# A change to a kernel

A Trainium2 kernel in raw Bass. Each change is traced through the code before it is run; then its result is given, and at the end why.

## The inputs

From the reference program:

~~~python
D_MODEL = 1024
BATCH = 1
SEQ = 256
DEPTH = 1
DEC_BATCH = 8
DEC_SEQ = 1
PAST_LEN = 2048
PAGE_SIZE = 128
CONV_CH = 384
CONV_WIDTH = 31
DIL_GROUPS = ((128, 1), (512, 4), (2048, 16))
DIL_HPG = 4
DIL_HEAD_DIM = 32
DIL_HEADS = 12
DIL_WIDTH = 384
MOBA_HEADS = 4
MOBA_HEAD_DIM = 64
MOBA_WIDTH = 256
MOBA_BLOCK = 256
MOBA_TOP_K = 3
MOBA_Q_CHUNK = 32
FF_HIDDEN = 4 * D_MODEL
N_BRANCH = 3
REL_BUCKETS = 32
REL_MAX_EXACT = 16
REL_MAX_DIST = 2048
N_ATT_HEADS = DIL_HEADS + MOBA_HEADS
NORM_EPS = 1e-6
IN_COLS = 2 * CONV_CH + 3 * DIL_WIDTH + 3 * MOBA_WIDTH + N_BRANCH * D_MODEL
kernel_name = 'gated_parallel_conv_dilated_moba_decoder_step'
F32 = jnp.float32
~~~

The reference program's inputs, by name, type and shape:

~~~text
x_prompt: float32 [1, 256, 1024]
x_sample: float32 [8, 1, 1024]
state_conv: float32 [1, 8, 30, 384]
state_dil_k0: float32 [1, 8, 128, 4, 32]
state_dil_v0: float32 [1, 8, 128, 4, 32]
state_dil_k1: float32 [1, 8, 512, 4, 32]
state_dil_v1: float32 [1, 8, 512, 4, 32]
state_dil_k2: float32 [1, 8, 2048, 4, 32]
state_dil_v2: float32 [1, 8, 2048, 4, 32]
cache_k: float32 [1, 160, 128, 4, 64]
cache_v: float32 [1, 160, 128, 4, 64]
page_table: int32 [8, 16]
rel_bias: float32 [32, 16]
norm_mix_g: float32 [1, 1024]
w_in: float32 [1, 1024, 5760]
b_gate: float32 [1, 3072]
conv_w: float32 [1, 31, 384]
conv_b: float32 [1, 384]
conv_ln_g: float32 [1, 384]
conv_ln_b: float32 [1, 384]
w_conv_out: float32 [1, 384, 1024]
dil_qn_g: float32 [1, 32]
dil_kn_g: float32 [1, 32]
w_dil_out: float32 [1, 128, 1024]
moba_qn_g: float32 [1, 64]
moba_kn_g: float32 [1, 64]
w_moba_out: float32 [1, 256, 1024]
w_out: float32 [1, 1024, 1024]
norm_ffn_g: float32 [1, 1024]
w_ff1: float32 [1, 1024, 4096]
w_ff2: float32 [1, 4096, 1024]
~~~

## The kernel

This version passes the check below. Parts that the changes do not touch are left out, as marked.

~~~python
from contextlib import ExitStack
import concourse.bass as bass
import numpy as np
from concourse import mybir
F32 = mybir.dt.float32
F32R = mybir.dt.float32r
I32 = mybir.dt.int32
U32 = mybir.dt.uint32
ALU = mybir.AluOpType
ACT = mybir.ActivationFunctionType
AX = mybir.AxisListType
P = 128
D = 1024
KD = D // P
SEQ, NS = 256, 8
T = SEQ + NS
C, KC, TAPS = 384, 3, 31
HALO = TAPS - 1
GROUPS = ((128, 1), (512, 4), (2048, 16))
NG, HPG, DH = 3, 4, 32
MH, ME, MW = 4, 64, 256
PAST, PAGE, BLOCK, TOPK = 2048, 128, 256, 3
NB = PAST // BLOCK
ROWS = 16
FF = 4 * D
FT = FF // P
BUCKETS, EXACT, MAXD = 32, 16, 2048
EPS = 1e-6
NEG = -1e30
TW = SEQ + P - 1
# ... lines 31 to 37 stand in the diff
Q_UNITS = [0, 1, 6, 7, 8]
QK = [0, 1, 2, 3, 6, 7, 8, 9, 10, 11]
BATCHES = [(0, 1), (2, 3), (4, 5, 6), (7, 8, 9)]
BATCH = [b for b, qs in enumerate(BATCHES) for _ in qs]
# ... lines 42 to 44 left out
for _k, _w in (("ident", P), ("eps", 1), ("sub8", 1), ("ones", P), ("sum32", DH), ("sum64", DH),
# ... lines 46 to 54 left out
for _k, _w in (("g_mix", KD), ("g_ffn", KD), ("b_gate", 3 * KD), ("conv_w", KC * TAPS), ("conv_b", KC),
# ... lines 56 to 64 left out
def shape_constants():
# ... lines 66 to 70 left out
    put("ident", np.eye(P))
# ... lines 72 to 87 left out
    for m in range(TW):
        d = 255 - m
        hot[bucket(d), OH_TOE + m] = 1.0
        for g, (w, dil) in enumerate(GROUPS):
            if d < 0 or d % dil or d > w:
# ... lines 93 to 98 left out
    for g, (w, dil) in enumerate(GROUPS):
        for i in range(P):
            hot[g * BUCKETS + bucket((P - i) * dil), OH_DIL + i] = 1.0
# ... lines 102 to 105 left out
def build_layer(nc, A, O):
    base = -(-nc.sbuf_base // 32) * 32
    room = nc.sbuf_usable_end - base
    scratch = nc.dram_tensor("bias_rows", [16, TW], F32).ap()
    with ExitStack() as ctx:
# ... lines 111 to 119 left out
            return t
        def sem(name):
            return ctx.enter_context(nc.semaphore(name))
        xT = sb("xT", [P, KD, T])
# ... lines 124 to 129 stand in the diff
        rawlo = [sb(f"rawlo{s}", [P, 3 * D], F32R, at=raw_at + s * 3 * D * 4) for s in range(3)]
        acts_at = place[0]
        acts = [sb(f"acts{k}", [P, KD, T], F32R) for k in range(2)]
        whi = [sb(f"whi{s}", [P, KD, P], F32R) for s in range(WR)]
# ... lines 134 to 141 left out
        uext = sb("uext", [P, KC, HALO + SEQ])
        usx = sb("usx", [P, KC, NS, TAPS])
# ... lines 144 to 150 left out
        scv = sb("scv", [NS * HALO // 2, 2, C], at=el_at + 2 * 640 * 4)
        unat = sb("unat", [HALO, C], at=el_at + 2048 * 4)
# ... lines 153 to 155 left out
        kv = [sb(f"kv{s}", [P, ROWS * MW]) for s in range(2)]
        kv.append(sb("kv2", [P, ROWS * MW], at=gates_at))
        stk = sb("stk", [P, NG, NS, P], at=gates_at + 4 * T * 4)
        stv = sb("stv", [P, NG, NS, P], at=kv_at)
        spread_at = place[0]
        stdc = sb("stdc", [3 * DH, 2, T])
        q2 = sb("q2", [2 * DH, 640], F32R)
# ... lines 163 to 167 left out
        tabm = sb("tabm", [P, 4 * MH + NG * HPG])
        bias = sb("bias", [P, 92])
        ptab = sb("ptab", [P, NS], I32)
        pidx = sb("pidx", [P, NS], I32)
        sm = sb("sm", [P, NS, ROWS * MH])
        sdp = sb("sd", [P, NG * 32 + DH - HPG])
        sd = sdp[:, 0:NG * 32]
        vo = sb("vo", [P, MW])
        vod = sb("vod", [P, MW])
        pnd = sb("pnd", [P, NG, NS])
        pnm = sb("pnm", [P, 2, NS])
        rnd = sb("rnd", [P, NG * NS, HPG])
# ... lines 180 to 193 left out
        t1 = sb("t1", [P, NG, 32])
# ... lines 195 to 204 left out
        ws = [[sb(f"ws{k}_{s}", [P, KD, P], F32R) for s in range(4)] for k in range(2)]
# ... lines 206 to 213 left out
        ps = ctx.enter_context(nc.psum_tensor("ps", [P, 8, 512], F32))
# ... lines 215 to 218 left out
        ident, ones = cst("ident"), cst("ones")
        ps_l = ps[:, 4:8, :].rearrange("p a b -> p (a b)")
        first_in, const_in, page_in, hot_in, small_in, state_in = (sem(n) for n in (
            "first_in", "const_in", "page_in", "hot_in", "small_in", "state_in"))
        unit_in = [sem(f"unit_in{u}") for u in range(3)]
        x_in = [sem(f"x_in{t}") for t in range(3)]
        w_in = [sem(f"w_in{s}") for s in range(3)]
        wo_in = [sem(f"wo_in{s}") for s in range(2)]
# ... lines 227 to 238 stand in the diff
        m_sum, inv_ready = sem("m_sum"), sem("inv_ready")
        z_done, z_evac = sem("z_done"), sem("z_evac")
        sq_ready, ms_done, std_done, qn_done = sem("sq_ready"), sem("ms_done"), sem("std_done"), sem("qn_done")
        rstd_done, expanded = sem("rstd_done"), sem("expanded")
        q2_clear, q2_hi, q_split, pick_ready = sem("q2_clear"), sem("q2_hi"), sem("q_split"), sem("pick_ready")
        nat_done, nat_evac = sem("nat_done"), sem("nat_evac")
        qb_done, prod_done, kred_done = sem("qb_done"), sem("prod_done"), sem("kred_done")
        padded, u_ready, conv_done, tap_ready = sem("padded"), sem("u_ready"), sem("conv_done"), sem("tap_ready")
        conv_step = [sem(f"conv_step{c}") for c in range(KC)]
        dve = sem("dve_step")
        new_prod, new_ready, new_dot, new_read = sem("new_prod"), sem("new_ready"), sem("new_dot"), sem("new_read")
        rows_placed, route_ready, route_dot, sel_ready, sel_turned, selT_ready, sel_spread, sel_read = (sem(n) for n in (
            "rows_placed", "route_ready", "route_dot", "sel_ready", "sel_turned", "selT_ready", "sel_spread", "sel_read"))
        mc_ready, mc_turned, dg_ready, max_spread, sub_ready, exp_done, sum_ready, den_dot, den_read = (
            sem(n) for n in ("mc_ready", "mc_turned", "dg_ready", "max_spread", "sub_ready", "exp_done",
                             "sum_ready", "den_dot", "den_read"))
        pvd_done, pvm_done, so_ready = sem("pvd_done"), sem("pvm_done"), sem("so_ready")
        vo_ready, vt_done, vod_ready, vd_turned, smz_clear = (sem(n) for n in (
            "vo_ready", "vt_done", "vod_ready", "vd_turned", "smz_clear"))
        mean_done, xc_ready, csq_ready, var_done, cstd, cy_ready, cyn, csg, cact_ready = (sem(n) for n in (
            "mean_done", "xc_ready", "csq_ready", "var_done", "cstd", "cy_ready", "cyn", "csg", "cact_ready"))
        score_done, l_read, l_ready, p_exp, p_ready, pt_done, pt_evac, o_done, o_evac = (sem(n) for n in (
            "score_done", "l_read", "l_ready", "p_exp", "p_ready", "pt_done", "pt_evac", "o_done", "o_evac"))
        gate_ready, br_done, br_read, m_ready = sem("gate_ready"), sem("br_done"), sem("br_read"), sem("m_ready")
        wo_done, x1_ready, x1_squared, x1_added, x1_summed, x1_std = (sem(n) for n in (
            "wo_done", "x1_ready", "x1_squared", "x1_added", "x1_summed", "x1_std"))
        h_hi, h_lo = sem("h_hi"), sem("h_lo")
        hi_ready, lo_ready, ff_done, bank_free = (sem(n) for n in (
            "hi_ready", "lo_ready", "ff_done", "bank_free"))
        ahi_ready, ra_ready, a_ready = sem("ahi_ready"), sem("ra_ready"), sem("a_ready")
        y_added, y_turned, y_evac = sem("y_added"), sem("y_turned"), sem("y_evac")
# ... lines 270 to 286 left out
        NAT = ([("q", U_MQ + t, 384 + P * t) for t in range(2)] + [("k", U_MK + t, 384 + P * t) for t in range(2)]
# ... lines 288 to 291 left out
        IT_SK, IT_V, ITEMS = NS, NS + 1, 2 * NS + 1
        SLOT = [0, 1, 2, 0, 1, 2, 0, 1] + [2] + [0, 1, 0, 1, 0, 1, 1, 0]
        kv_parts = [1] * 8 + [3] + [1] * 8
        kv_arrived = [16 * sum(kv_parts[k] for k in range(s + 1) if SLOT[k] == SLOT[s]) for s in range(ITEMS)]
        SPREAD_BANK = [4, 4, 5, 5] * 2 + [6, 4, 5, 6, 4, 5, 6, 4]
        SPREAD_WAITS = [0] * 4 + [2, 2, 4, 4] + [0, 6, 8, 9, 10, 11, 12, 13]
        NAT_AT = {3.5: (0, 1), 10: (2, 3), 11: (4,), 12: (5,), 15: (6, 7), 17: (8,), 18: (9,), 19: (10, 11),
# ... lines 299 to 317 stand in the diff
            if u < NU:
                part = raw3(u // 3, rawlo if low else raw)
            else:
# ... lines 321 to 336 left out
        def tap_buffer(k):
            return rx[:, 0:SEQ] if k % 3 == 2 else squ[:, k % 3, 0:SEQ]
# ... lines 339 to 348 left out
        def square(q):
            return rx[:, :] if q % 3 == 2 else squ[:, q % 3]
# ... lines 351 to 354 left out
        def load_bias(eng, b):
            w = SUB[b]
            rows = el[b % 2][:, :].rearrange("p (h g c) -> p h g c", g=4, c=w)
            for k, h in enumerate(HEADS[b]):
                src = bass.AP(scratch.tensor, h * TW + SEQ - w, [[1, P], [HPG * TW, 4], [1, w]])
                eng.dma_start(rows[:, k], src).then_inc(e_in[b % 2], 16)
        @block.sync
        def _(sp):
# ... lines 363 to 366 left out
            def load(c):
# ... lines 368 to 377 left out
                elif c < 15:
                    k = CHUNK_ORDER[c]
                    sp.dma_start(raw3(c), w_in_v[:, :, k * C:(k + 1) * C]).then_inc(w_in[c % 3], 16)
                elif c == BR0:
                    sp.dma_start(rawb(c), w_co).then_inc(w_in[c % 3], 16)
                elif c == BR1:
# ... lines 384 to 393 left out
            def copy_state(n):
                for g in (1, 2):
                    w = GROUPS[g][0]
                    for src, dst in ((state[g][0], state[g][2]), (state[g][1], state[g][3])):
                        a = src.rearrange("l n w h e -> (l n) (w h e)")[bass.ds(n, 1), P:w * P]
                        b = dst.rearrange("l n w h e -> (l n) (w h e)")[bass.ds(n, 1), 0:(w - 1) * P]
                        sp.dma_start(b, a).then_inc(copied, 16)
            for c in list(range(BR0)) + [BR1, BR0, WO0]:
                load(c)
                if c == 4:
# ... lines 404 to 409 stand in the diff
                        t0 = 0 if w > P else 1
                        for src, o in ((knat, O[f"dk{g}_p"]), (vnat, O[f"dv{g}_p"])):
                            sp.dma_start(o.rearrange("l b (t p) h e -> p (l b t) (h e)", p=P),
                                         src[:, t0:2, g * P:(g + 1) * P]).then_inc(stored, 16)
# ... lines 414 to 416 left out
                    for src, o in ((knat, O["k_p"]), (vnat, O["v_p"])):
                        sp.dma_start(o.rearrange("l b (t p) h e -> p (l b t) (h e)", p=P),
                                     src[:, :, 384:640]).then_inc(stored, 16)
# ... lines 420 to 422 left out
                if c == 11:
# ... lines 424 to 426 left out
                    sp.dma_start(o[:, HALO - 1, :], snat[:, 1280:1664]).then_inc(conv_stored, 16)
                    sp.dma_start(o[:, 0:HALO - 1, :],
                                 A["state_conv"].rearrange("l n t c -> (l n) t c")[:, 1:HALO, :]).then_inc(conv_stored, 16)
                    sp.wait_ge(stored, 16 * 16)
# ... lines 431 to 439 stand in the diff
                        sp.dma_start(stv[:, g], src[:, 0]).then_inc(sv_in, 16)
            load(NCH - 1)
            load(NCH - 2)
            def load_ff(i, s, second):
                if second:
                    c = i * 4 + s
                    src = w2_v[:, (s % 2) * 16:(s % 2) * 16 + 16, bass.ds(i * 256 + (s // 2) * P, P)]
                    sp.dma_start(fraw[s][:, :].rearrange("p (k n) -> p k n", n=P), src).then_inc(fw_in[s], 16)
                else:
                    src = w1_v[:, :, bass.ds(i * 1024 + s * 256, 256)]
                    sp.dma_start(fraw[s][:, :].rearrange("p (k n) -> p k n", n=256), src).then_inc(fw_in[s], 16)
            sp.wait_ge(br_done, KD)
            for s in range(4):
# ... lines 453 to 455 left out
                if s == 2:
                    for src, dst in ((state[0][0], state[0][2]), (state[0][1], state[0][3])):
                        a = src.rearrange("l n w h e -> (l n) (w h e)")[:, P:P * P]
# ... lines 459 to 469 left out
            def store_y(m):
                sp.wait_ge(y_evac, m + 1)
                sp.dma_start(yp[:, :, bass.ds(m * P, P)], ynat[:, bass.ds(m * 3, 2), :]).then_inc(y_stored, 16)
                sp.dma_start(ys[:, bass.ds(m * P, P)], ynat[0:NS, bass.ds(m * 3 + 2, 1), :].rearrange(
# ... lines 474 to 496 left out
        def _(pool):
# ... lines 498 to 503 left out
            for a in range(4):
                pool.dma_start(tabm[a * BUCKETS:(a + 1) * BUCKETS, a * MH:(a + 1) * MH],
                               A["rel_bias"][:, NG * HPG:]).then_inc(tab_in, 16)
# ... lines 507 to 515 stand in the diff
                n = s - IT_V
                if s == 2:
                    pool.wait_ge(x_turned, 5)
# ... lines 519 to 526 stand in the diff
                    pool.wait_ge(pvm_done, n - 1)
                elif n == 6:
# ... lines 529 to 543 stand in the diff
                                   ).then_inc(wlo_ready, 1)
            def new_products():
                pool.wait_ge(z_evac, U_B)
                pool.wait_ge(qn_done, len(QK))
# ... lines 548 to 550 left out
                a = pnd[:, :, :].rearrange("p g n -> p (g n)").unsqueeze(2).broadcast_to([P, NG * NS, HPG])
                b = cst("hmask").unsqueeze(1).broadcast_to([P, NG * NS, HPG])
# ... lines 553 to 556 left out
            def gate_sample():
                pool.wait_ge(z_evac, U_G)
                pool.tensor_tensor(usx[:, :, :, HALO], ca[:, :, SEQ:T], cb[:, :, SEQ:T], ALU.mult).then_inc(u_ready, 1)
            def gate_prompt(c):
                pool.tensor_tensor(uext[:, c, HALO:], ca[:, c, 0:SEQ], cb[:, c, 0:SEQ], ALU.mult).then_inc(u_ready, 1)
# ... lines 562 to 564 left out
                pool.tensor_tensor(ca[:, 2, 0:SEQ], ca[:, 2, 0:SEQ], tap_buffer(k), ALU.add).then_inc(conv_step[2], 1)
            for u in range(NU + KD):
                low(u)
                for k in ADD_AT.get(u, ()):
# ... lines 569 to 574 stand in the diff
                    pool.wait_ge(qb_done, 2 * NS)
                    pool.memset(smz[:, :, :], 0.0).then_inc(smz_clear, 1)
                if u == U_G + 3:
                    new_products()
                if u == U_G + 2:
                    gate_sample()
                    gate_prompt(0)
                if u == U_G + 3:
                    gate_prompt(1)
# ... lines 584 to 594 stand in the diff
                ins.then_inc(x_turned, 1)
                for t in range(2):
                    pe.wait_ge(x_in[t], 16)
                    for i in range(KD):
                        at = i % 2 * SEQ + t * P
                        ins = pe.transpose(ps[:, i // 2, at:at + P], xnat[:, t, i * P:(i + 1) * P], ident)
                        if t and i % 2:
                            ins.then_inc(x_turned, 1)
# ... lines 603 to 608 stand in the diff
                elif i == 5:
                    pe.wait_ge(x_out_dve, 3)
                elif i == 7:
                    pe.wait_ge(h_ready, 1)
                for t, n in ((2, NS), (0, P), (1, P)):
                    ins = pe.transpose(ps[:, H_BANK[i], t * P:t * P + n], xs[0:n, t, i * P:(i + 1) * P], ident[0:n, 0:n])
                ins.then_inc(h_turned, 1)
            def bias_tables():
# ... lines 617 to 621 left out
                pe.wait_ge(tab_in, 16 * (4 + NG))
# ... lines 623 to 625 left out
                pe.matmul(ps[:, 3, 64:64 + NG * HPG], hot[0:NG * BUCKETS, OH_DIL:OH_DIL + P],
                          tabm[0:NG * BUCKETS, 4 * MH:], start=True, stop=True)
# ... lines 628 to 645 left out
            def mean_square(b):
# ... lines 647 to 649 left out
                for i, q in enumerate(BATCHES[b]):
# ... lines 651 to 654 left out
            def expand(q):
# ... lines 656 to 660 left out
                elif i == 0 and b:
# ... lines 662 to 666 left out
            def natural(i):
                kind, u, _ = NAT[i]
                bank = 2 + i % 2
                if i in (2, 3):
                    pe.wait_ge(bias_copied, 2)
                elif i > 3 and NAT[i - 2][0] == "q":
                    pe.wait_ge(q_split, sum(x[0] == "q" for x in NAT[:i - 1]))
                elif i > 3:
# ... lines 675 to 677 left out
                elif kind == "v":
                    pe.wait_ge(z_evac, u + 1)
                if kind in "kv":
                    for t in range(2):
                        pe.transpose(ps[:, bank, t * P:(t + 1) * P], qkv[:, u, t * P:(t + 1) * P], ident)
                if kind in "qkv":
                    ins = pe.transpose(ps[0:NS, bank, 256:384], qkv[:, u, SEQ:T], ident)
                elif kind == "s":
                    pe.wait_ge(state_in, 16)
                    for t in range(2):
                        ins = pe.transpose(ps[:, bank, t * 120:(t + 1) * 120], scv[:, t, u * P:(u + 1) * P],
                                           ident[0:120, 0:120])
                else:
                    pe.wait_ge(u_ready, u + 2)
                    pe.transpose(ps[0:HALO, bank, 0:P], uext[:, u, SEQ:SEQ + HALO], ident)
                    ins = pe.transpose(ps[0:NS, bank, 256:384], usx[:, u, :, HALO], ident)
                ins.then_inc(nat_done, 1)
            def spread_query(n):
# ... lines 696 to 703 left out
                pe.matmul(spread_bank(n), sel, q2[:, lo:hi], start=True, stop=True).then_inc(qb_done, 1)
# ... lines 705 to 716 left out
            def turn_selection():
                pe.wait_ge(sel_ready, 1)
                pe.transpose(ps[0:NB, 3, 392:424], selb[:, :], ident[0:32, 0:32]).then_inc(sel_turned, 1)
# ... lines 720 to 722 left out
            def turn_max():
                pe.wait_ge(sel_read, 1)
                pe.wait_ge(mc_ready, 2)
                pe.transpose(ps[0:64, 3, 256:384], mc[:, :], ident).then_inc(mc_turned, 1)
# ... lines 727 to 729 left out
            def denominators():
                pe.wait_ge(sum_ready, 2)
                pe.wait_ge(cstd, 1)
                pe.matmul(ps[:, 2, 0:64], ones, ssum[:, :], start=True, stop=True).then_inc(den_dot, 1)
            def values_dilated():
                pe.wait_ge(sv_in, 16 * NG)
                pe.wait_ge(padded, 2)
                pe.wait_ge(pt_evac, 12)
                for half in range(2):
                    for g in range(NG):
                        for j in range(4):
                            n = 4 * half + j
                            ins = pe.matmul(ps[j * DH:(j + 1) * DH, 5, half * P:(half + 1) * P],
                                            sdp[:, g * 32 + 4 * n:g * 32 + 4 * n + DH], stv[:, g, n],
                                            start=g == 0, stop=g == NG - 1, tile_position=(0, j * DH))
                ins.then_inc(pvd_done, 1)
            def turn_dilated():
                pe.wait_ge(vod_ready, 1)
                for half in range(2):
                    ins = pe.matmul(ps[:, 6, 16 * half:16 * half + 16], vod[:, half * P:(half + 1) * P], cst("pick16"),
                                    start=True, stop=True)
                ins.then_inc(vd_turned, 1)
            def values_moba(n):
                it = IT_V + n
                if n == 0:
                    pe.wait_ge(exp_done, 4)
                elif n == 4:
                    pe.wait_ge(vo_ready, 1)
                pe.wait_ge(kv_in[SLOT[it]], kv_arrived[it])
                vv = kv[SLOT[it]][:, :].rearrange("p (r c) -> p r c", c=MW)
# ... lines 760 to 770 left out
            def conv_mean():
                pe.wait_ge(conv_done, 1)
                for c in range(KC):
                    pe.wait_ge(conv_step[c], TAPS)
# ... lines 775 to 782 left out
            def scores(b):
                if b == 0:
                    pe.wait_ge(mc_ready, 2)
                    pe.wait_ge(conv_done, 1)
                    pe.wait_ge(qn_done, len(QK))
# ... lines 788 to 795 stand in the diff
                    for k, h in enumerate(HEADS[b]):
                        r = slice(h * DH, (h + 1) * DH)
                        pe.matmul(out[:, k, g], qkv[r, U_DQ + g, qs], qkv[r, U_DK + g, 0:w], start=True, stop=True)
                for k, h in enumerate(HEADS[b]):
                    r = slice(h % 2 * ME, (h % 2 + 1) * ME)
                    ins = pe.matmul(out[:, k, 3], qkv[r, U_MQ + h // 2, qs], qkv[r, U_MK + h // 2, 0:w], start=True, stop=True)
# ... lines 802 to 811 stand in the diff
                        ins.then_inc(pt_done, 1)
            def values_prompt(t):
                pe.wait_ge(pt_evac, 12 if t else 4)
# ... lines 815 to 818 left out
                steps = [(g, k) for g in range(NG) for k in range(t + 1)]
                for i, (g, k) in enumerate(steps):
# ... lines 821 to 831 left out
            def branches(i):
                if i == 0:
                    pe.wait_ge(so_ready, 2)
                    pe.wait_ge(o_evac, 2)
# ... lines 836 to 853 left out
                exact(ps[:, 6 + i % 2, 0:T], NU + i, None if i else m_ready).then_inc(wo_done, 1)
            def sum_x1():
                pe.wait_ge(x1_added, KD - 2)
# ... lines 857 to 866 stand in the diff
                if at in MEAN_AT:
                    mean_square(MEAN_AT[at])
                for i in NAT_AT.get(at, ()):
# ... lines 870 to 886 left out
                if at in TURN_AT:
                    turn_probs(TURN_AT[at])
                if at in SCORES_AT:
                    scores(SCORES_AT[at])
                if at in VALUES_AT:
                    values_prompt(VALUES_AT[at])
                if at in SUM_AT:
                    if SUM_AT[at] == 4:
                        turn_sums(0)
                    values_moba(SUM_AT[at])
                if at == DIL_AT:
                    values_dilated()
                if at == TURN_DIL_AT:
                    turn_dilated()
                if at == TURN_SUM_AT:
                    turn_sums(1)
                if at == MEAN_CONV_AT:
                    conv_mean()
                if at == VAR_CONV_AT:
                    conv_var()
                if at == DEN_AT:
# ... lines 908 to 917 left out
            def product(bank, s, rhs, first, last):
                for k in range(KD):
                    for a, b in ((0, 0), (0, 1), (1, 0)):
                        ins = pe.matmul(ps[:, bank, 0:T], ws[a][s][:, k], rhs[b][k],
# ... lines 922 to 932 left out
            def turn_output(i, m):
                pe.wait_ge(y_added, i * 2 + m + 3)
                for t, n in ((0, P), (1, P), (2, NS)):
                    ins = pe.transpose(ps[0:n, 6 + m, t * P:(t + 1) * P], yT[:, m, t * P:t * P + n], ident)
# ... lines 937 to 957 left out
        def _(sc):
# ... lines 959 to 962 left out
            for k, t in enumerate((2, 0, 1)):
# ... lines 964 to 975 left out
            def x_out(b):
                sc.wait_ge(x_turned, b + 2)
                sc.copy(xT[:, 2 * b:2 * b + 2, 0:SEQ], ps[:, b, :].rearrange("p (a c) -> p a c", a=2)
                        ).then_inc(x_out_act, 1)
            def high(u):
                c = u // 3 if u < NU else WO0 + (u - NU) // 3
                if c == 0:
                    sc.wait_ge(unit_in[u], 16)
                elif c > WO0:
                    sc.wait_ge(wo_in[c - WO0 - 1], 16)
                else:
                    sc.wait_ge(w_in[c % 3], arrived[c])
                if WR <= u < NU + WR:
                    sc.wait_ge(z_done, u - WR + 1)
                elif u >= NU + WR:
                    sc.wait_ge(wo_done, u - NU - WR + 1)
# ... lines 992 to 999 stand in the diff
                "(s q) c -> q s c", s=2)).then_inc(state_in, 16)
            for u in range(1, WR):
                high(u)
            def take(j):
# ... lines 1004 to 1018 left out
                if j == U_G:
                    sc.wait_ge(rows_out, 16)
                if j == U_G + KD:
                    sc.wait_ge(kred_done, 6)
                if j == U_G + KD + 4:
                    sc.wait_ge(kred_done, NS + 1)
                if j < 15:
                    sc.copy(qkv[:, j], z).then_inc(z_evac, 1)
                elif j < U_A:
                    sc.activation(cb[:, j - U_B], z, ACT.Sigmoid).then_inc(z_evac, 1)
                elif j < U_G:
# ... lines 1030 to 1038 left out
            def natural_out(i):
                kind, u, col = NAT[i]
                bank = 2 + i % 2
                sc.wait_ge(nat_done, i + 1)
                if i == 0:
                    sc.wait_ge(q2_clear, 1)
                    sc.wait_ge(const_in, 16)
                    sc.copy(pickq[:, :], cst("pickq", 2 * DH)).then_inc(pick_ready, 1)
                if kind == "q":
                    sc.copy(q2[0:NS, col:col + P], ps[0:NS, bank, 256:384]).then_inc(q2_hi, 1)
                    return
                if kind in "kv":
                    dst = knat if kind == "k" else vnat
                    sc.copy(dst[:, :, col:col + P], ps[:, bank, 0:256].rearrange("p (t c) -> p t c", t=2))
                if kind == "u":
                    sc.copy(unat[:, col:col + P], ps[0:HALO, bank, 0:P])
                if kind == "s":
                    sc.copy(usx[:, u, :, 0:HALO], ps[:, bank, 0:240].rearrange("p (n t) -> p n t", n=NS)
                            ).then_inc(nat_evac, 1)
                else:
                    off = {"k": 0, "v": 640, "u": 1280}[kind] + col
                    sc.copy(snat[:, off:off + P], ps[0:NS, bank, 256:384]).then_inc(nat_evac, 1)
            def place_rows():
                sc.wait_ge(qn_done, len(QK))
                sc.copy(ps[:, 7, 0:64], bias[:, 0:64])
                sc.copy(ps[:, 7, 64:64 + KC * TAPS], param[:, POFF["conv_w"][0]:POFF["conv_w"][1]]).then_inc(rows_placed, 1)
# ... lines 1065 to 1077 left out
            def dilated_out():
                sc.wait_ge(pvd_done, 1)
                sc.copy(vod[:, :], ps[:, 5, 0:256]).then_inc(vod_ready, 1)
# ... lines 1081 to 1093 left out
            def tap(k):
                w = param[:, POFF["conv_w"][0] + 2 * TAPS + k:POFF["conv_w"][0] + 2 * TAPS + k + 1]
                src = uext[:, 2, k:k + SEQ]
                if k == 0:
                    sc.wait_ge(u_ready, KC + 1)
                    sc.wait_ge(padded, 1)
                    sc.activation(ca[:, 2, 0:SEQ], src, ACT.Identity, bias=par("conv_b", 2), scale=w).then_inc(conv_step[2], 1)
# ... lines 1101 to 1103 left out
                sc.activation(tap_buffer(k), src, ACT.Copy, scale=w).then_inc(tap_ready, 1)
# ... lines 1105 to 1115 left out
            def probs_out(b):
                for k in range(4):
                    sc.wait_ge(pt_done, 4 * b + k + 1)
                    sc.copy(el[b % 2][:, k * 512:(k + 1) * 512], ps[:, 4 + k, :]).then_inc(pt_evac, 1)
            def outputs_out(t):
                sc.wait_ge(o_done, t + 1)
                sc.copy(oT[:, :, t * P:(t + 1) * P], ps[:, 4, 0:3 * P].rearrange("p (a c) -> p a c", c=P)[:, :, ::-1]
                        ).then_inc(o_evac, 1)
            for j in range(NU):
# ... lines 1125 to 1127 left out
                if j + WR < NU:
                    high(j + WR)
                if j + 0.5 in MEAN_AT:
                    deviation(MEAN_AT[j + 0.5])
                for at in (j, j + 0.5):
# ... lines 1133 to 1136 left out
                    if at in EXP_AT:
                        prompt_exp(EXP_AT[at])
                    if at in SCALE_AT:
                        prompt_scale(SCALE_AT[at])
                    if at in TURN_AT:
                        probs_out(TURN_AT[at])
                    if at in VALUES_AT:
                        outputs_out(VALUES_AT[at])
                    if at == PLACE_AT:
                        place_rows()
                    if at == WARM_EXP_AT:
# ... lines 1148 to 1152 left out
                    if SUM_AT.get(at) in (3, 7):
                        sums_out(SUM_AT[at] // 4)
                    if at == DIL_AT:
                        dilated_out()
                    if at == MEAN_CONV_AT:
                        conv_square()
                    if at == VAR_CONV_AT:
                        conv_deviation()
                    if at == AFFINE_AT:
# ... lines 1162 to 1166 left out
            for i in range(KD):
                sc.activation(gv[:, :, i], gv[:, :, i], ACT.Sigmoid).then_inc(gate_ready, 1)
                if 1 <= i <= WR:
                    high(NU + i - 1)
# ... lines 1171 to 1185 left out
            for i in range(KD):
# ... lines 1187 to 1190 left out
                else:
                    if i >= 3:
                        sc.wait_ge(x1_added, i - 2)
                    sc.activation(squ[:, i % 2], xT[:, i], ACT.Square).then_inc(x1_squared, 1)
                if i < KD - WR:
                    high(NU + i + WR)
# ... lines 1197 to 1215 left out
            def rows_back(i, m):
                sc.wait_ge(y_turned, i * 2 + m + 1)
                sc.copy(ynat[:, bass.ds(i * 6 + m * 3, 2), :], ps[:, 6 + m, 0:256].rearrange("p (t c) -> p t c", t=2))
                sc.copy(ynat[0:NS, bass.ds(i * 6 + m * 3 + 2, 1), :], ps[0:NS, 6 + m:7 + m, 256:384]).then_inc(y_evac, 1)
# ... lines 1220 to 1234 left out
        @block.vector
        def _(v):
            steps = [0]
            def step(ins):
# ... lines 1239 to 1244 stand in the diff
            v.wait_ge(first_in, 16)
            v.tensor_scalar(pidx[:, :], ptab[:, :], float(PAGE // ROWS), cst("sub8"), ALU.mult, ALU.add
                            ).then_inc(idx_ready, 1)
            for k, t in enumerate((2, 0, 1)):
# ... lines 1249 to 1252 left out
            for b in (2, 3):
                v.wait_ge(x_turned, b + 2)
                v.tensor_copy(xT[:, 2 * b:2 * b + 2, 0:SEQ], ps[:, b, :].rearrange("p (a c) -> p a c", a=2)
                              ).then_inc(x_out_dve, 1)
# ... lines 1257 to 1274 left out
            def query_low(i):
                _, u, col = NAT[i]
                v.wait_ge(q2_hi, Q_UNITS.index(u) + 1)
                v.tensor_tensor(q2[DH:DH + NS, col:col + P], ps[0:NS, 2 + i % 2, 256:384],
                                q2[0:NS, col:col + P].bitcast(F32), ALU.subtract).then_inc(q_split, 1)
            def score_cache(n):
                k = kv[SLOT[n]][:, :].rearrange("p (r c) -> p r c", c=MW)
                v.wait_ge(kv_in[SLOT[n]], kv_arrived[n])
                v.wait_ge(qb_done, n // 2 * 2 + 2)
                q = spread_bank(n).unsqueeze(1).broadcast_to([P, ROWS, MW])
                v.tensor_tensor(k, k, q, ALU.mult).then_inc(prod_done, 1)
            def sum_heads(n):
                v.wait_ge(prod_done, n + 1)
# ... lines 1288 to 1294 stand in the diff
                                    spread_bank(NS + n).rearrange("p (g c) -> p g c", g=NG), ALU.mult
                                    ).then_inc(prod_done, 1)
                if hi == NS:
                    v.wait_ge(prod_done, 2 * NS)
                    v.tensor_reduce(ps[:, 5, 0:96], stk[:, :, :, :].rearrange("p g n (h e) -> p (g n h) e", e=DH), AX.X,
                                    ALU.add).then_inc(kred_done, 1)
            def taps(lo, hi):
                w = param[:, POFF["conv_w"][0]:POFF["conv_w"][1]].rearrange("p (c k) -> p c k", c=KC)
                for k in range(lo, hi):
                    for c in range(2):
                        src, acc = uext[:, c, k:k + SEQ], taps_at(c)
                        if k == 0:
                            v.wait_ge(u_ready, KC + 1)
                            v.wait_ge(padded, 1)
                            v.wait_ge(nat_evac, N_U)
                            v.tensor_scalar(acc, src, w[:, c, 0:1], par("conv_b", c), ALU.mult, ALU.add
                                            ).then_inc(conv_step[c], 1)
                        else:
                            v.wait_ge(conv_step[c], k)
                            v.scalar_tensor_tensor(ca[:, c, 0:SEQ] if k == TAPS - 1 else acc, src, w[:, c, k:k + 1], acc,
                                                   ALU.mult, ALU.add).then_inc(conv_step[c], 1)
            def sample_taps():
# ... lines 1317 to 1319 left out
                w = ps[:, 7, 64:64 + KC * TAPS].rearrange("p (c k) -> p c k", c=KC)
                for c in range(KC):
                    step(v.tensor_tensor(usx[:, c], usx[:, c], w[:, c:c + 1, :].broadcast_to([P, NS, TAPS]), ALU.mult))
# ... lines 1323 to 1330 left out
            def new_rows():
                v.wait_ge(new_dot, 1)
                v.wait_ge(bias_copied, 2)
                for g in range(4):
                    cols = slice(g * 32, g * 32 + 32)
                    v.scalar_tensor_tensor(nh(ln[:, cols]), nh(ps[:, 3, 256 + g * 32:288 + g * 32]), s_d if g < NG else s_m,
                                           rows_n(76 + 4 * g, 4), ALU.mult, ALU.add).then_inc(new_read, 1)
            def route_sums():
                v.wait_ge(kred_done, NS)
# ... lines 1340 to 1345 left out
            def state_logits():
                v.wait_ge(kred_done, NS + 1)
                for g in range(NG):
# ... lines 1349 to 1352 left out
                v.tensor_reduce(mc[:, 0:32], sd.rearrange("p (g m) -> p m g", g=NG), AX.X, ALU.max
                                ).then_inc(mc_ready, 1)
                step(v.tensor_reduce(lmax[:, :], ln[:, 0:96].rearrange("p (g m) -> p m g", g=NG), AX.X, ALU.max))
# ... lines 1356 to 1377 left out
            def spread_maxima():
# ... lines 1379 to 1381 left out
                v.tensor_tensor(dg[:, :], ident[0:64, 0:64], mm.broadcast_to([64, 64]), ALU.mult).then_inc(dg_ready, 1)
            def subtract_maxima():
# ... lines 1384 to 1387 left out
                gd = top_m[:, 0:32].unsqueeze(1).broadcast_to([P, NG, 32])
                v3 = sd.rearrange("p (g m) -> p g m", g=NG)
# ... lines 1390 to 1393 left out
                v3 = ln[:, 0:96].rearrange("p (g m) -> p g m", g=NG)
                v.tensor_tensor(v3, v3, gd, ALU.subtract).then_inc(sub_ready, 1)
                v.tensor_tensor(ln[:, 96:128], ln[:, 96:128], top_m[:, 32:64], ALU.subtract).then_inc(sub_ready, 1)
            def sample_sums():
                v.wait_ge(exp_done, 4)
                v.tensor_reduce(ssum[:, 0:32], sd.rearrange("p (g m) -> p m g", g=NG), AX.X, ALU.add
# ... lines 1400 to 1404 left out
                step(v.tensor_reduce(lmax[:, :], ln[:, 0:96].rearrange("p (g m) -> p m g", g=NG), AX.X, ALU.add))
# ... lines 1406 to 1411 left out
            def outputs_dilated():
                v.wait_ge(vd_turned, 1)
                vd = qkv[:, U_DV:U_DV + 3, SEQ:T].unsqueeze(3).broadcast_to([P, NG, NS, HPG])
                t1v = t1[:, :, :].rearrange("p g (n h) -> p g n h", h=HPG)
                step(v.tensor_tensor(t1v, ln[:, 0:96].rearrange("p (g n h) -> p g n h", g=NG, h=HPG), vd, ALU.mult))
# ... lines 1417 to 1433 left out
            def conv_center():
                v.wait_ge(conv_step[2], TAPS)
# ... lines 1436 to 1447 left out
            def prompt_logits(b):
# ... lines 1449 to 1453 left out
                v.scalar_tensor_tensor(e[:, :, 3 * w:], z[:, :, 3 * w:], s_m, e[:, :, 3 * w:], ALU.mult, ALU.add
                                       ).then_inc(l_read, 1)
                v.wait_ge(l_read, b + 1)
# ... lines 1457 to 1459 left out
            def prompt_probs(b):
                v.wait_ge(p_exp, PARTS[b + 1])
                v.reciprocal(pinv[:, PARTS[b]:PARTS[b + 1]], psum_[:, PARTS[b]:PARTS[b + 1]]).then_inc(inv_ready, 1)
# ... lines 1463 to 1506 left out
            state_logits()
            sample_taps()
            spread_maxima()
# ... lines 1510 to 1526 stand in the diff
            outputs_dilated()
            outputs_moba()
            conv_swish()
# ... lines 1530 to 1559 left out
            for i in range(KD):
# ... lines 1561 to 1564 left out
                if i >= 2:
# ... lines 1566 to 1568 left out
                    v.tensor_tensor(rx[:, :], rx[:, :], squ[:, (i - 1) % 2], ALU.add).then_inc(x1_added, 1)
# ... lines 1570 to 1579 left out
            def hidden_split(i, u, ahead):
# ... lines 1581 to 1586 left out
                v.tensor_copy(as_[0][:, bass.ds(t, 1)], ra[:, u % 2:u % 2 + 1]).then_inc(ahi_ready, 1)
                v.wait_ge(ahi_ready, i * 8 + u + 1)
                v.tensor_tensor(as_[1][:, bass.ds(t, 1)], ra[:, u % 2:u % 2 + 1], as_[0][:, bass.ds(t, 1)].bitcast(F32),
# ... lines 1590 to 1597 left out
            def add_residual(i, m):
                v.wait_ge(ff_done, i * 8 + 4 * m + 40)
                v.tensor_tensor(yT[:, m:m + 1], xT[:, bass.ds(i * 2 + m, 1)], ps[:, 4 + m:5 + m, 0:T], ALU.add
# ... lines 1601 to 1614 left out
_OUTS = [("y_prompt", (1, SEQ, D)), ("y_sample", (NS, 1, D)), ("conv_p", (1, 1, HALO, C)), ("conv_s", (1, NS, HALO, C))] \
    + [(f"d{x}{g}_p", (1, 1, min(GROUPS[g][0], SEQ), HPG, DH)) for g in range(NG) for x in "kv"] \
    + [(f"d{x}{g}_s", (1, NS, GROUPS[g][0], HPG, DH)) for g in range(NG) for x in "kv"] \
    + [("k_p", (1, 1, SEQ, MH, ME)), ("v_p", (1, 1, SEQ, MH, ME)), ("k_s", (1, NS, 1, MH, ME)), ("v_s", (1, NS, 1, MH, ME))]
def kernel(**inputs):
# ... lines 1620 to 1625 left out
    a["param"] = np.concatenate(
        [cols(inputs["norm_mix_g"], KD), cols(inputs["norm_ffn_g"], KD), cols(inputs["b_gate"], 3 * KD),
         np.asarray(inputs["conv_w"])[0].reshape(TAPS, KC, P).transpose(2, 1, 0).reshape(P, KC * TAPS),
         cols(inputs["conv_b"], KC), cols(inputs["conv_ln_g"], KC), cols(inputs["conv_ln_b"], KC)]
        + [np.tile(np.asarray(inputs[n])[0], r)[:, None] for n, r in
           (("dil_qn_g", 4), ("dil_kn_g", 4), ("moba_qn_g", 2), ("moba_kn_g", 2))], axis=1)
    a["page_rows"] = np.ascontiguousarray(np.repeat(np.asarray(inputs["page_table"]).T, PAGE // ROWS, axis=0))
# ... lines 1633 to 1641 left out
    return tuple(r.results[0][f"out_{n}"] for n, _ in _OUTS)
~~~

## The check

Each version is built for the chip and then run in the instruction-level simulator with its race detector on. The run must end, and the outputs must be finite and agree with the reference within bounds. A version can fail by a data race, a semaphore race, a deadlock, NaN or inf, wrong values, a read of memory that it has not written, or a refusal by the build. The simulator fills memory that was never written with NaN and refuses most reads of bytes that still belong to an earlier tile.

## Change 1, to the kernel above

~~~diff
--- before.py
+++ after.py
@@ -31,7 +31,7 @@
 CHUNK_ORDER = [5, 6, 2, 3, 4, 1, 0] + list(range(7, 15))
 UNITS = [3 * c + k for c in CHUNK_ORDER for k in range(3)]
 WR = 3
-WARM = 4
+WARM = (10, 4, 1)
 H_BANK = [4, 5, 6, 7, 1, 2, 3, 4]
 U_MQ, U_MK, U_MV, U_DQ, U_DK, U_DV, U_B, U_A, U_G = 0, 2, 4, 6, 9, 12, 15, 18, 21
 NU = len(UNITS)
@@ -124,6 +124,7 @@
         const = sb("const", [P, NCONST])
         param = sb("param", [P, NPARAM])
         squ = sb("squ", [P, 2, T])
+        idle = squ[:, 0, 0:P]
         rx = sb("rx", [P, T])
         raw_at = place[0]
         raw = [sb(f"raw{s}", [P, 3 * D]) for s in range(3)]
@@ -227,12 +228,12 @@
         kv_in = [sem(f"kv_in{s}") for s in range(3)]
         e_in = [sem(f"e_in{s}") for s in range(2)]
         fw_in = [sem(f"fw_in{s}") for s in range(4)]
-        rows_out, sv_in = sem("rows_out"), sem("sv_in")
+        rows_out, sk_in, sv_in = sem("rows_out"), sem("sk_in"), sem("sv_in")
         tab_clear, tab_in = sem("tab_clear"), sem("tab_in")
         stored, conv_stored, copied, y_stored = sem("stored"), sem("conv_stored"), sem("copied"), sem("y_stored")
         x_squared, x_std, x_scaled, h_turned, h_ready = (sem(n) for n in (
             "x_squared", "x_std", "x_scaled", "h_turned", "h_ready"))
-        x_turned, x_out_dve, x_out_act = sem("x_turned"), sem("x_out_dve"), sem("x_out_act")
+        x_turned, x_out_dve, x_out_act, idle_clear = (sem(n) for n in ("x_turned", "x_out_dve", "x_out_act", "idle_clear"))
         rows_made, bias_made, bias_copied = sem("rows_made"), sem("bias_made"), sem("bias_copied")
         idx_ready = sem("idx_ready")
         whi_ready, wlo_ready, hin_hi, m_hi = sem("whi_ready"), sem("wlo_ready"), sem("hin_hi"), sem("m_hi")
@@ -299,19 +300,19 @@
                   20: (12,), 21: (13, 14), 21.5: (15, 16), 22: (17,), 22.5: (18,), 23: (19,), 25: (20,)}
         SPREAD_AT = {4: (0, 1, 2, 3), 13: (4, 5), 17: (6, 7), 26: (8, 9, 10), 28: (11, 12, 13), 29: (14, 15)}
         NEW_AT, ROUTE_AT, TURN_SEL_AT, SPREAD_SEL_AT, TURN_MAX_AT, SPREAD_MAX_AT, EXPS_AT = 24, 27, 27.5, 28, 30.5, 31, 31.5
-        PLACE_AT, WARM_EXP_AT, AFFINE_AT = 22, 26, 43.5
-        SCORES_AT = {31.5: 0, 33: 1, 35.5: 2}
-        EXP_AT = {32.5: 0, 34: 1, 37: 2}
-        SCALE_AT = {33.5: 0, 35.5: 1, 37.5: 2}
-        TURN_AT = {34: 0, 37: 1, 38.5: 2}
-        VALUES_AT = {35: 0, 39.5: 1}
-        SUM_AT = {32.5: 0, 33.5: 1, 34.5: 2, 36: 3, 37.5: 4, 38: 5, 40: 6, 41: 7}
-        DIL_AT, TURN_DIL_AT, TURN_SUM_AT = 39, 41.5, 42.5
-        MEAN_CONV_AT, VAR_CONV_AT, DEN_AT = 40.5, 42, 43
+        PLACE_AT, WARM_EXP_AT, AFFINE_AT = 22, 26, 42.5
+        SCORES_AT = {31.5: 0, 33: 1, 38: 2}
+        EXP_AT = {32.5: 0, 33.5: 1, 39.5: 2}
+        SCALE_AT = {33: 0, 35: 1, 40: 2}
+        TURN_AT = {34.5: 0, 37: 1, 41: 2}
+        VALUES_AT = {35.5: 0, 42: 1}
+        SUM_AT = {32.5: 0, 33.5: 1, 35: 2, 36.5: 3, 37.5: 4, 39: 5, 42.5: 6, 43: 7}
+        DIL_AT, TURN_DIL_AT, TURN_SUM_AT = 40.5, 42, 44
+        MEAN_CONV_AT, VAR_CONV_AT, DEN_AT = 39.5, 41.5, 43.5
         TAP_AT = {23 + k / 2: k for k in range(TAPS)}
         ADD_AT = {26 + k: tuple(x for x in (2 * k, 2 * k + 1) if 0 < x < TAPS) for k in range((TAPS + 1) // 2)}
-        KV_AT = {2: 0, 3: 1, 5: 2, 10: 3, 13: 4, 16: 5, 18: 6, 21: 7, 23: 8, 25: 9, 28: 10, 34: 11, 35: 12, 36: 13, 38: 14,
-                 40: 15, 41: 16}
+        KV_AT = {2: 0, 3: 1, 5: 2, 10: 3, 13: 4, 16: 5, 18: 6, 21: 7, 25: 9, 28: 10, 35: 11, 36: 12, 37: 13, 38: 14,
+                 41: 15, 43: 16}
         s_d, s_m = DH ** -0.5, ME ** -0.5
         state = [(A[f"state_dil_k{g}"], A[f"state_dil_v{g}"], O[f"dk{g}_s"], O[f"dv{g}_s"]) for g in range(3)]
         def raw_unit(u, low=False):
@@ -404,6 +405,11 @@
                     sp.wait_ge(rows_made, 1)
                     sp.dma_start(scratch, trow[:, :]).then_inc(rows_out, 16)
                     sp.wait_ge(rows_out, 16)
+                if c == 9:
+                    sp.wait_ge(kred_done, 6)
+                    for g, (w, dil) in enumerate(GROUPS):
+                        src = state[g][0].rearrange("l n (i d) h e -> i d (l n) (h e)", d=dil)
+                        sp.dma_start(stk[:, g], src[:, 0]).then_inc(sk_in, 16)
                 if c == 10:
                     sp.wait_ge(nat_evac, N_V)
                     for g, (w, _) in enumerate(GROUPS):
@@ -431,9 +437,10 @@
                     load_bias(sp, 0)
                     sp.wait_ge(conv_stored, 16 * 3)
                     load_bias(sp, 1)
-                if c == 14:
+                if c == 13:
                     sp.wait_ge(o_done, 1)
                     load_bias(sp, 2)
+                if c == 14:
                     sp.wait_ge(pvm_done, 5)
                     for g, (w, dil) in enumerate(GROUPS):
                         src = state[g][1].rearrange("l n (i d) h e -> i d (l n) (h e)", d=dil)
@@ -507,9 +514,6 @@
             for g in range(NG):
                 pool.dma_start(tabm[g * BUCKETS:(g + 1) * BUCKETS, 4 * MH + g * HPG:4 * MH + (g + 1) * HPG],
                                A["rel_bias"][:, g * HPG:(g + 1) * HPG]).then_inc(tab_in, 16)
-            pool.memset(uext[:, :, 0:HALO], 0.0).then_inc(padded, 1)
-            pool.memset(sdp[:, NG * 32:], 0.0).then_inc(padded, 1)
-            pool.memset(q2[:, :].bitcast(F32), 0.0).then_inc(q2_clear, 1)
             pool.wait_ge(idx_ready, 1)
             pages = [A[k].rearrange("l n (c r) h e -> (l n c) (r h e)", r=ROWS) for k in ("cache_k", "cache_v")]
             def load_kv(s):
@@ -519,8 +523,6 @@
                     pool.wait_ge(x_scaled, 3)
                 elif 3 <= s < NS:
                     pool.wait_ge(kred_done, s - 2)
-                elif s == IT_SK:
-                    pool.wait_ge(kred_done, 6)
                 elif n in (0, 1):
                     pool.wait_ge(kred_done, 7 + n)
                 elif n in (2, 3, 4, 5):
@@ -529,15 +531,10 @@
                     pool.wait_ge(pvm_done, 6)
                 elif n == 7:
                     pool.wait_ge(pvd_done, 1)
-                if s == IT_SK:
-                    for g, (w, dil) in enumerate(GROUPS):
-                        src = state[g][0].rearrange("l n (i d) h e -> i d (l n) (h e)", d=dil)
-                        pool.dma_start(stk[:, g], src[:, 0]).then_inc(kv_in[SLOT[s]], 16)
-                else:
-                    n = s if s < IT_SK else s - IT_V
-                    pool.indirect_dma_start(kv[SLOT[s]][:, :], None, pages[s >= IT_V],
-                                            bass.IndirectOffsetOnAxis(ap=pidx[:, n:n + 1], axis=0)
-                                            ).then_inc(kv_in[SLOT[s]], 16)
+                n = s if s < IT_SK else s - IT_V
+                pool.indirect_dma_start(kv[SLOT[s]][:, :], None, pages[s >= IT_V],
+                                        bass.IndirectOffsetOnAxis(ap=pidx[:, n:n + 1], axis=0)
+                                        ).then_inc(kv_in[SLOT[s]], 16)
             def low(u):
                 pool.wait_ge(whi_ready, u + 1)
                 pool.tensor_tensor(raw_unit(u, True), raw_unit(u), whi[u % WR][:, :, :].bitcast(F32), ALU.subtract
@@ -569,6 +566,9 @@
                     add_tap(k)
                 if u == 0:
                     pool.dma_start(hot[:, :], A["hot"]).then_inc(hot_in, 16)
+                    pool.memset(uext[:, :, 0:HALO], 0.0).then_inc(padded, 1)
+                    pool.memset(sdp[:, NG * 32:], 0.0).then_inc(padded, 1)
+                    pool.memset(q2[:, :].bitcast(F32), 0.0).then_inc(q2_clear, 1)
                 if u in KV_AT:
                     load_kv(KV_AT[u])
                 if u == 32:
@@ -584,11 +584,11 @@
                     gate_prompt(2)
         @block.tensor
         def _(pe):
-            def warm():
+            def warm(bank, n):
+                for _ in range(n):
+                    pe.matmul(ps[:, bank, 0:P], idle, idle, start=True, stop=True)
+            def turn_x():
                 pe.wait_ge(first_in, 16)
-                for _ in range(WARM):
-                    pe.matmul(ps[:, KD - 1, 0:P], ident, ident, start=True, stop=True)
-            def turn_x():
                 pe.wait_ge(x_in[2], 16)
                 for i in range(KD):
                     ins = pe.transpose(ps[:, 4, i * NS:(i + 1) * NS], xnat[0:NS, 2, i * P:(i + 1) * P], ident[0:NS, 0:NS])
@@ -603,6 +603,7 @@
             def turn_h(i):
                 if i == 0:
                     pe.wait_ge(x_out_dve, 1)
+                    pe.wait_ge(x_out_act, 1)
                     pe.wait_ge(x_scaled, 3)
                 elif i == 4:
                     pe.wait_ge(x_out_act, 2)
@@ -788,8 +789,7 @@
                 elif b == 1:
                     pe.wait_ge(l_read, 1)
                 else:
-                    pe.wait_ge(pt_evac, 4)
-                    pe.wait_ge(o_evac, 1)
+                    pe.wait_ge(pt_evac, 8)
                 w, qs = SUB[b], slice(P if b else 0, SEQ if b else P)
                 out = ps_l.rearrange("p (h g c) -> p h g c", g=4, c=w)
                 for g in range(NG):
@@ -802,10 +802,10 @@
                 ins.then_inc(score_done, 1)
             def turn_probs(b):
                 pe.wait_ge(p_ready, PARTS[b + 1])
-                if b < 2:
-                    pe.wait_ge(l_read, b + 2)
+                if b == 1:
+                    pe.wait_ge(o_evac, 1)
                 else:
-                    pe.wait_ge(pt_evac, 8)
+                    pe.wait_ge(l_read, b // 2 + 2)
                 for c in range(16):
                     ins = pe.transpose(ps[:, 4 + c // 4, c % 4 * P:(c % 4 + 1) * P], el[b % 2][:, c * P:(c + 1) * P], ident)
                     if c % 4 == 3:
@@ -857,10 +857,14 @@
                 pe.matmul(ps[:, 0, 0:T], ones, rx[:, :], start=True, stop=False)
                 pe.wait_ge(x1_squared, KD)
                 pe.matmul(ps[:, 0, 0:T], ones, squ[:, (KD - 1) % 2], start=False, stop=True).then_inc(x1_summed, 1)
-            warm()
+            pe.wait_ge(idle_clear, 1)
+            warm(KD - 1, WARM[0])
             turn_x()
+            warm(KD - 1, WARM[1])
             for i in range(KD):
                 turn_h(i)
+                if i in (2, 5):
+                    warm(0, WARM[2])
             def extras(at):
                 for q in EXPAND_AT.get(at, ()):
                     expand(q)
@@ -992,8 +996,9 @@
                 sc.copy(whi[u % WR][:, :, :], raw_unit(u)).then_inc(whi_ready, 1)
             x_out(0)
             x_out(1)
-            high(0)
             for i in range(KD):
+                if i == 2:
+                    high(0)
                 sc.wait_ge(h_turned, i + 1)
                 sc.activation(acts[0][:, i], ps[:, H_BANK[i], 0:T], ACT.Copy, scale=par("g_mix", i)).then_inc(hin_hi, 1)
             sc.dma_start(scv[:, :, :], A["state_conv"].rearrange("l n t c -> (l n t) c").rearrange(
@@ -1239,6 +1244,7 @@
                 steps[0] += 1
                 ins.then_inc(dve, 1)
                 v.wait_ge(dve, steps[0])
+            v.memset(idle, 0.0).then_inc(idle_clear, 1)
             v.wait_ge(x_turned, 1)
             v.tensor_copy(xT[:, :, SEQ:T], ps[:, 4, 0:KD * NS].rearrange("p (i n) -> p i n", n=NS)).then_inc(x_out_dve, 1)
             v.wait_ge(page_in, 16)
@@ -1288,7 +1294,7 @@
                 v.tensor_reduce(sm[:, n], kv[SLOT[n]][:, :].rearrange("p (a e) -> p a e", e=ME), AX.X, ALU.add
                                 ).then_inc(kred_done, 1)
             def score_state(lo, hi):
-                v.wait_ge(kv_in[SLOT[IT_SK]], kv_arrived[IT_SK])
+                v.wait_ge(sk_in, 16 * NG)
                 for n in range(lo, hi):
                     v.wait_ge(qb_done, NS + n + 1)
                     v.tensor_tensor(stk[:, :, n], stk[:, :, n],
@@ -1510,17 +1516,16 @@
             taps(0, 1)
             subtract_maxima()
             prompt_logits(0)
-            taps(1, 3)
+            taps(1, 6)
+            prompt_probs(0)
             prompt_logits(1)
-            prompt_probs(0)
             sample_sums()
-            taps(3, 13)
+            taps(6, 8)
             prompt_probs(1)
-            taps(13, 23)
+            taps(8, 28)
             prompt_logits(2)
-            taps(23, 25)
+            taps(28, TAPS)
             prompt_probs(2)
-            taps(25, TAPS)
             conv_center()
             conv_scale()
             sample_denominators()
~~~

### Trace

1. The diff, in order.
- `WARM` becomes (10, 4, 1); `idle = squ[:, 0, 0:P]`; new semaphores `sk_in`, `idle_clear`.
- The tables `SCORES_AT`, `EXP_AT`, `SCALE_AT`, `TURN_AT`, `VALUES_AT`, `SUM_AT`, `DIL_AT` and neighbours move; `KV_AT` loses item 8.
- Sync: `stk` loads at c == 9; `load_bias(sp, 2)` moves to c == 13.
- Pool: three memsets move to u == 0; the `IT_SK` branch goes.
- PE: `warm(bank, n)` reads `idle`; `turn_h(0)` adds a wait; `scores(2)` and `turn_probs` waits change.
- Scalar: `high(0)` moves to i == 2.
- Vector: memset of `idle`; `score_state` waits on `sk_in`; the taps/logits/probs order changes.

2. Warm-up. `v.memset(idle, 0.0).then_inc(idle_clear, 1)` is the first visible Vector instruction, and PE waits `idle_clear` 1 before its first matmul, so the bytes are written. The ten first matmuls and four later ones write bank 7, which `turn_x` (banks 0 to 4) leaves alone; `turn_h(3)` reaches bank 7 later on the same PE queue. Do the single ones in bank 0 collide with `x_out(0)`, which reads bank 0? `turn_h(0)` now has `pe.wait_ge(x_out_act, 1)`, ahead of `warm(0, 1)` at i = 2. That closes it. Whether the omitted early square lines write `squ` is not printed.

3. `stk`. It starts at gates_at + 4·264·4 = 4224 bytes and overlaps `kv2`, 16 KiB from gates_at. Slot 2 held items 2 and 5. Sync waits `kred_done` 6, the sum of item 5, before its three DMAs. Each adds 16 to `sk_in`, total 48, and `score_state` waits 16·3 = 48. Items after 8 use only slots 0 and 1, so the unchanged `kv_parts[8] = 3` feeds no later `kv_arrived`.

4. Can that Sync wait hold itself up? It comes after `load(9)`, so units up to 29 have their chunks. Item 5 is issued by Pool at u = 16, and query 5 is spread at 13. The former Pool wait for `kred_done` 6 stood at u = 23, with less work released, so the new place asks less. The later `take` at 33 waits `kred_done` 9, which keeps gates off `stk`.

5. Pool memsets. `padded` reaches 2 and `q2_clear` 1 at u = 0, after `low(0)`, which needs `whi_ready` 1 from `high(0)` at i = 2. Neither needs these memsets. The first users (`natural_out(0)` at 3.5, which writes into `q2`, the taps from 23, `values_dilated`) wait on those semaphores.

6. Value items. At u = 35 item 11 waits `pvm_done` 1 (PE at 32.5). At u = 36 item 12 waits 2 (33.5). At u = 37 item 13 waits 3 (35, item 11 already issued). At u = 38 item 14 waits 4 (36.5). At u = 41 item 15 waits 6 (39). At u = 43 item 16 waits `pvd_done` 1, from `values_dilated` at 40.5. The last rests on step 9.

7. Probability waits. `turn_probs(0)` takes the else branch: `l_read` 0 // 2 + 2 = 2, met by `prompt_logits(1)` after `scores(1)` at 33, before turn 0 at 34.5. For b = 1 it waits `o_evac` 1, from values 0 at 35.5; logits 1 were read already under the earlier wait. For b = 2 it is `l_read` 3. `scores(2)` at 38 waits `pt_evac` 8, from turn 1 at 37. Among the scores, the turns and values 0, banks 4 to 7 are ordered. On Vector, `prompt_probs(0)` now precedes `prompt_logits(1)`, so `p_ready` for block 0 does not wait on later PE work.

8. `load_bias(sp, 2)` refills `el[0]` after `o_done` 1 (values 0 at 35.5). Units up to 41 have their chunks when Sync waits at c == 13, so no loop forms. Then c == 14 waits `pvm_done` 5, from 37.5, and loads `stv`, which lies in slot 0 whose last item so far (13) is done.

9. `values_dilated`. The function is not in the diff and still begins:
`pe.wait_ge(sv_in, 16 * NG)`, `pe.wait_ge(padded, 2)`, `pe.wait_ge(pt_evac, 12)`.
Who brings `pt_evac` to 12? Only `probs_out(b)` increments it in the printed lines, four times per call after `sc.wait_ge(pt_done, 4 * b + k + 1)`: block 0 gives 4, block 1 gives 8, block 2 gives 12. For block 2 Scalar needs `pt_done` 9 to 12, which come from PE's `turn_probs(2)`.
Places before the change: turn 2 at 38.5, `DIL_AT` 39, so the turns were issued first. After the change: `TURN_AT = {34.5: 0, 37: 1, 41: 2}` and `DIL_AT` = 40.5.

10. Could the two be issued the other way round? Both calls sit in the same `extras(at)`, selected by `at in TURN_AT` and `at == DIL_AT`; the textual order of TURN before DIL matters only for equal `at`. The places step through units and halves, so 40.5 comes before 41. PE's wait instruction is in its own stream; the Trainium skill describes one instruction stream and program counter per engine, and the 64-deep window pulls only LDWEIGHTS ahead, never a later transpose past a sequencer wait.
At 40.5 `pt_evac` stands at 8. Scalar at 41 would wait `pt_done` 9; PE stands at 40.5 waiting for 12. The circle is PE → Scalar → PE, and no other engine increments either semaphore.

11. Nothing softens this. `scores(2)` at 38 has filled banks 4 to 7, and `values_dilated` writes bank 5; the wait at 12 is a real wait at a value above 8. Pool at u = 43 then also hangs on `pvd_done`, and Sync and Vector starve behind PE.

12. Forecast. Warm-up, `stk`, bias and slot moves close on their waits in the printed lines. The reordering of `DIL_AT` before turn 2 leaves PE waiting for an evacuation of transposes it has yet to issue, on every schedule. Deadlock is expected.

Verdict before the run: it deadlocks (chance of passing: 3 in 100).

### Result

The version deadlocked.

~~~text
DeadlockException: Deadlock detected!
simulate(): machine quiescent with 47 timeline(s) still parked — deadlock:
  core 0 I-230: parked on SemWait { wait: SyncWait { sync_type: semaphore, id: 154, ant_name: Some("z_done"), wait_mode: sem_ge_imm, wait_value: Some(42), wait_reg: None }, receive_overhead_ns: 0 }
  core 0 I-2406: parked on SemWait { wait: SyncWait { sync_type: semaphore, id: 223, ant_name: Some("pt_evac"), wait_mode: sem_ge_imm, wait_value: Some(12), wait_reg: None }, receive_overhead_ns: 29 }
  core 0 I-4087: parked on SemWait { wait: SyncWait { sync_type: semaphore, id: 200, ant_name: Some("pvd_done"), wait_mode: sem_ge_imm, wait_value: Some(1), wait_reg: None }, receive_overhead_ns: 8 }
[cut]
~~~

## Trying a fix

Steps 9 and 10 found it: I-2406 is the PE wait for `pt_evac` 12 in `values_dilated`, issued at `DIL_AT` 40.5 before `turn_probs(2)` at 41. `z_done` 42 and `pvd_done` 1 starve behind it. The repair issues the turn first and keeps the wait guarding bank 5.

~~~diff
--- before.py
+++ after.py
@@ -308,5 +308,5 @@
         VALUES_AT = {35.5: 0, 42: 1}
         SUM_AT = {32.5: 0, 33.5: 1, 35: 2, 36.5: 3, 37.5: 4, 39: 5, 42.5: 6, 43: 7}
-        DIL_AT, TURN_DIL_AT, TURN_SUM_AT = 40.5, 42, 44
+        DIL_AT, TURN_DIL_AT, TURN_SUM_AT = 41.5, 42, 44
         MEAN_CONV_AT, VAR_CONV_AT, DEN_AT = 39.5, 41.5, 43.5
         TAP_AT = {23 + k / 2: k for k in range(TAPS)}
~~~

At 41.5 both PE and Scalar have passed turn 2, so `pt_evac` can reach 12 before bank 5 is written. `dilated_out` moves along and still precedes `turn_dilated` at 42; Pool's wait for `pvd_done` at u = 43 comes after `low(43)`, so PE is not held. The convolution variance shares 41.5, with DIL first on both engines. The risk is a hidden race: unprinted users of `squ` or of the banks, which the deadlock may have covered. Chance of passing: 86 in 100.

The patched version passed the check.

The pass bears out the order: with turn 2 issued first, `pt_evac` 12 is reachable. This cures the fault with every wait kept, and the checker found no race, so the risk named for `squ` and the banks did not show. The patched version was not run on a chip. Given up is the place 40.5 for the dilated values, ahead of turn 2; the other moves stay. No other printed place needs mending.

## Why change 1 failed

A wait placed ahead of work on its own engine must not count what that work sets off: `values_dilated` counts three blocks of four copies, and the third block hangs on PE's own later transposes. Before the change, turn 2 at 38.5 preceded `DIL_AT` 39, so the same wait could be met.

A chip would hang too (not run): the Trainium skill's page "Debugging Trainium Hangs" lists unsatisfiable semaphore waits as a cause.

The trace in hindsight. Steps 9 and 10 decided it, and their count and order hold. One detail of step 10 is false: Scalar does not get to 41 to wait `pt_done` 9. It stops at 40.5, where `dilated_out` waits `pvd_done` 1, which PE raises only after its own wait. The circle still closes through PE, and `pt_done` 9 would not come in any case. Step 11's Pool hang on `pvd_done` fits the message, but so does Scalar's wait. Step 2 left open whether unseen early lines write `squ`; the patched version keeps the warm-up unchanged and passes, which settles that for the checker only. The shown part of the message holds no wait of Vector's, so its starving is not confirmed by it.

To carry over. When a schedule table moves one step past another on the same engine, list every semaphore count the earlier step waits for and check that the work producing it is still issued before that wait; then recheck which reads of the shared PSUM bank the old order protected.
